# State-space, convolution and gated mixing followed by a routed expert layer

A Trainium2 kernel in raw Bass, and a series of changes to it. Each change is traced through the code, then its result is given.

One SBUF tensor `arena` holds the SBUF data at fixed float32 column offsets, and `pb` is PSUM with its eight banks of 512 columns. Each engine runs its own program, and named semaphores order them: `Chain` waits for an engine's own finished operations, while `slot_full` and `block_done` hand three weight slots between the loads and the tensor engine. In a loop of `KC` = 8 turns Pool builds the rotation tables `er`, `ei` and `dec`, the tensor engine fills banks 4 and 5, ACT copies them out, and DVE rotates and scans. For routing, twelve transposed blocks of `xn` pass through banks 6, 7, 0 and 1 into `XNT`, and DVE picks two experts per token. A loop over 32 experts follows, with a narrow or a wide path chosen by each expert's token count.

## The inputs

The reference program's inputs, by name, type and shape:

~~~text
x_prompt: float32 [1, 256, 2048]
x_sample: float32 [1, 32, 2048]
state_ssm_re: float32 [1, 1, 64, 64]
state_ssm_im: float32 [1, 1, 64, 64]
cache_conv: float32 [1, 1, 30, 1024]
norm_mix_g: float32 [1, 2048]
w_in: float32 [1, 2048, 7168]
lam_re: float32 [1, 64, 64]
lam_im: float32 [1, 64, 64]
log_dt: float32 [1, 64]
b_re: float32 [1, 64, 64, 16]
b_im: float32 [1, 64, 64, 16]
c_re: float32 [1, 64, 16, 64]
c_im: float32 [1, 64, 16, 64]
d_skip: float32 [1, 64, 16]
w_ssm_glu: float32 [1, 1024, 4096]
conv_w: float32 [1, 31, 1024]
conv_b: float32 [1, 1024]
conv_ln_g: float32 [1, 1024]
conv_ln_b: float32 [1, 1024]
w_conv_out: float32 [1, 1024, 2048]
w_out: float32 [1, 2048, 2048]
norm_ffn_g: float32 [1, 2048]
w_router_group: float32 [1, 2048, 4]
b_router_group: float32 [1, 4]
w_router_expert: float32 [1, 2048, 32]
b_router_expert: float32 [1, 32]
w_exp_gate: float32 [1, 32, 2048, 256]
w_exp_up: float32 [1, 32, 2048, 256]
w_exp_down: float32 [1, 32, 256, 2048]
norm_final_g: float32 [2048]
~~~

## The kernel

This version passes the check below. Parts that the changes do not touch are left out, as marked.

~~~python
import math
from contextlib import ExitStack
import concourse.bass as bass
from concourse import mybir
from concourse.alu_op_type import AluOpType as ALU
F32 = mybir.dt.float32
I32 = mybir.dt.int32
ACT = mybir.ActivationFunctionType
AX = mybir.AxisListType.X
P = 128
D = 2048
KD = D // P
DC = 1024
KC = DC // P
TP, TS = 256, 32
N = TP + TS
TOK, NT = 96, N // 96
G, PS, HC = 64, 64, 16
PAIRS = G // 2
QP = 4
TAPS = 31
PAD = TAPS - 1
VW = PAD + TP + PAD + TS
CW = VW - PAD
SMP = PAD + TP
EXPERTS, EG, EPG, FE = 32, 4, 8, 256
SLOTS = 2 * N
NARROW, WIDE = 64, N
XW_COLS = 800
assert SLOTS - (NARROW + 1) + WIDE <= XW_COLS
EPS = 1e-6
ROUND = 12582912.0
# ... lines 33 to 35 left out
SLOT = 4096
class Slots:
    def __init__(self):
        self.fills = [0, 0, 0]
    def use(self, slot):
        self.fills[slot] += 1
        return self.fills[slot] - 1
    def loop(self, plan, turns):
        first = [self.fills[s] for s in plan]
        for s in plan:
            self.fills[s] += turns
        assert len(set(plan)) == len(plan)
        return first
class Chain:
    def __init__(self, eng, sem):
        self.eng, self.sem, self.n, self.turn = eng, sem, 0, 0
    def __call__(self, ins):
        self.n += 1
        ins.then_inc(self.sem, 1)
        self.eng.wait_ge(self.sem, self.turn + self.n)
    def enter(self, i, per_turn):
        self.turn, self.start, self.per_turn = i * per_turn, self.n, per_turn
    def leave(self, turns):
        assert self.n - self.start == self.per_turn, self.n - self.start
        self.n = self.start + turns * self.per_turn
        self.turn = 0
def build(nc, i_, o_, xt_dram, slots_dram):
    ctx = ExitStack()
    with ctx:
        arena = ctx.enter_context(nc.sbuf_tensor("arena", [P, 53000], F32))
        pb = ctx.enter_context(nc.psum_tensor("pb", [P, 8, 512], F32))
        made = {}
        def sem(name):
            if name not in made:
                made[name] = ctx.enter_context(nc.semaphore(name))
            return made[name]
        def at(off, *shape, rows=P):
            size = math.prod(shape)
            v = arena[0:rows, off:off + size]
            if len(shape) == 2:
                v = v.rearrange("p (a b) -> p a b", b=shape[1])
            if len(shape) == 3:
                v = v.rearrange("p (a b c) -> p a b c", b=shape[1], c=shape[2])
            return v
        RING = [s * SLOT for s in range(3)]
        IDENT, ONES, CV, TRI = 12288, 12416, 12544, 13016
        WR, RB = 13112, 13688
        FO = 13828
        S1F = 14340
        IDX = 14352
        CNTI, OFFI = 14364, 14396
        MAG, INJ = 14428, 14460
        FIN = 14524
        PAR = 14652
        REV = 14660
        XN, SG, UT, VP, ALLW = 14888, 19496, 28712, 31016, 33800
        XRI, E, DEC, W, T = 37896, 40200, 42504, 43656, 45960
        ACC, UCUR, BCUR, CCUR = 47112, 47430, 47718, 47974
        EL, SBT = 48230, 50278
        PT = 50278
        XNAT = 37896
        XT = SG
        ROWS, LD, BR, CR, CACHE = 44400, 44912, 44928, 45952, 46976
        SPA = 37896
        BBP, CPAD = 40200, 42248
        VOUT = SG + 4608
        YB, MU = 33800, 36104
        SBT2, SQ, MT, HT = 37896, 39048, 42504, 47392
        XNT, OH, GW, TMP, XG, Y = 19496, 25640, 27368, 29096, 30824, 14888
        GATE, XW, IOT, HID, RT = 43624, 44424, 44424, 45448, 45448
        HN, GF, YG = 30824, 36968, 14888
# ... lines 107 to 116 left out
        def cols(w, c0, width):
            return w[:, bass.ds(c0, width)].rearrange("(k p) c -> p k c", p=P)
        def slot_view(s, width):
            return ring[s].rearrange("p (k c) -> p k c", c=width)
        U_PLAN = [0, 1, 2, 0]
        V_PLAN, G_PLAN, GLU_PLAN, CO_PLAN, WO_PLAN, EXP_PLAN = [2, 1], [0, 1], [2, 0], [1, 2], [0, 1], [2, 0, 1]
        plan = Slots()
        u_fill = [plan.use(s) for s in U_PLAN]
        v_fill = plan.loop(V_PLAN, 4)
        g_fill = plan.loop(G_PLAN, 8)
        glu_fill = plan.loop(GLU_PLAN, 4)
        co_fill = plan.loop(CO_PLAN, 2)
        wo_fill = plan.loop(WO_PLAN, 4)
        exp_fill = plan.loop(EXP_PLAN, EXPERTS)
        def first_slot(eng, e, wide):
            return eng.value_load(at(OFFI, EXPERTS, rows=1).bitcast(I32)[0:1, bass.ds(e, 1)], min_val=0,
                                  max_val=SLOTS - (NARROW + 1) if wide else SLOTS)
        @block.sync
        def _(sp):
            slots = Slots()
            def load(s, fill, src, width):
                sp.wait_ge(sem(f"block_done{s}"), fill)
                sp.dma_start(slot_view(s, width), src).then_inc(sem(f"slot_full{s}"), 16)
            x_p, x_s = i_["x_prompt"][0], i_["x_sample"][0]
# ... lines 141 to 180 left out
            f = slots.loop([2, 0, 1], EXPERTS)
            sp.wait_ge(sem("block_done1"), exp_fill[2])
            with sp.Fori(0, EXPERTS) as e:
                load(2, f[0] + e, gate[bass.ds(e, 1)].rearrange("e (k p) c -> p (e k) c", p=P), FE)
# ... lines 185 to 193 left out
            for j in range(NT):
                sp.wait_ge(sem("y_done"), j + 1)
                if j < 2:
                    sp.dma_start(o_["y_prompt"][0, j * TOK:(j + 1) * TOK, :], o[:, j, 0, :]).then_inc(sem("out_sp"), 16)
                else:
                    sp.dma_start(o_["y_prompt"][0, 192:256, :], o[0:64, j, 0, :]).then_inc(sem("out_sp"), 16)
                    sp.dma_start(o_["y_sample"][0], o[64:96, j, 0, :]).then_inc(sem("out_sp"), 16)
            sp.wait_ge(sem("out_sp"), 64)
        @block.gpsimd
        def _(po):
            chain = Chain(po, sem("po_chain"))
            po.memset(ident, 0.0).then_inc(sem("po_chain"), 1)
            po.memset(tri, 1.0).then_inc(sem("po_chain"), 1)
            po.memset(ones, 1.0).then_inc(sem("consts"), 1)
            chain.n += 2
            po.wait_ge(sem("po_chain"), 2)
            po.affine_select(out=ident, in_=ident, compare_op=ALU.not_equal, fill=1.0, base=0,
                             pattern=[[-1, P]], channel_multiplier=1).then_inc(sem("consts"), 1)
            po.affine_select(out=tri, in_=tri, compare_op=ALU.is_gt, fill=0.0, base=0,
                             pattern=[[1, TOK]], channel_multiplier=-1).then_inc(sem("consts"), 1)
            po.iota(at(REV, EXPERTS).bitcast(I32), pattern=[[-1, EXPERTS]], base=EXPERTS,
                    channel_multiplier=0).then_inc(sem("consts"), 1)
            po.iota(at(PAR, 1).bitcast(I32), pattern=[[0, 1]], base=0,
                    channel_multiplier=1).then_inc(sem("consts"), 1)
            po.memset(vp[:, :, 0:PAD], 0.0).then_inc(sem("vp_pad"), 1)
            po.wait_ge(sem("v_done"), 4)
            po.wait_ge(sem("prep_done"), 1)
            dec = at(DEC, QP, N)
            chain(po.memset(dec, 0.0))
            elr, eli = at(EL, PAIRS, 16), at(EL + 512, PAIRS, 16)
            ehr, ehi = at(EL + 1024, PAIRS, 16), at(EL + 1536, PAIRS, 16)
            er, ei = at(E, QP, N), at(E + QP * N, QP, N)
            pt, pt2 = at(PT, QP, 16, 16), at(PT + 1024, QP, 16, 16)
            er4 = er[:, :, 0:TP].rearrange("p q (a b) -> p q a b", b=16)
            ei4 = ei[:, :, 0:TP].rearrange("p q (a b) -> p q a b", b=16)
            po.wait_ge(sem("w_free"), 1)
            with po.Fori(0, KC) as i:
                chain.enter(i, 4)
                hi = [t[:, bass.ds(i * QP, QP), :].unsqueeze(3).to_broadcast([P, QP, 16, 16]) for t in (ehr, ehi)]
                lo = [t[:, bass.ds(i * QP, QP), :].unsqueeze(2).to_broadcast([P, QP, 16, 16]) for t in (elr, eli)]
                po.wait_ge(sem("rot_done"), i)
                po.tensor_tensor(er4, hi[0], lo[0], ALU.mult)
                po.tensor_tensor(pt, hi[1], lo[1], ALU.mult).then_inc(sem("po_chain"), 1)
                po.tensor_tensor(ei4, hi[0], lo[1], ALU.mult)
                po.tensor_tensor(pt2, hi[1], lo[0], ALU.mult).then_inc(sem("po_chain"), 1)
                chain.n += 2
                po.wait_ge(sem("po_chain"), chain.turn + chain.n)
                po.tensor_tensor(er4, er4, pt, ALU.subtract).then_inc(sem("po_chain"), 1)
                po.tensor_tensor(ei4, ei4, pt2, ALU.add).then_inc(sem("po_chain"), 1)
                chain.n += 2
                po.wait_ge(sem("po_chain"), chain.turn + chain.n)
                one = ones[:, 0:TS].unsqueeze(1).to_broadcast([P, QP, TS])
                po.tensor_tensor(er[:, :, TP:N], er[:, :, 0:TS], one, ALU.mult).then_inc(sem("tab_ready"), 1)
                po.tensor_tensor(ei[:, :, TP:N], ei[:, :, 0:TS], one, ALU.mult).then_inc(sem("tab_ready"), 1)
                mag = at(MAG, PAIRS)[:, bass.ds(i * QP, QP)].unsqueeze(2)
                po.tensor_copy(dec[:, :, 1:TP], mag.to_broadcast([P, QP, TP - 1])).then_inc(sem("tab_ready"), 1)
                po.tensor_copy(dec[:, :, TP + 1:N], mag.to_broadcast([P, QP, TS - 1])).then_inc(sem("tab_ready"), 1)
            chain.leave(KC)
            po.wait_ge(sem("block_done1"), wo_fill[1] + 4)
            po.iota(at(IOT, SLOTS, rows=TOK).bitcast(I32), pattern=[[1, SLOTS]], base=0,
                    channel_multiplier=0).then_inc(sem("iota_done"), 1)
            xg = at(XG, KD, XW_COLS)
            po.memset(xg[:, :, SLOTS:XW_COLS], 0.0).then_inc(sem("xg_pad"), 1)
            po.memset(at(GATE, XW_COLS)[:, SLOTS:XW_COLS], 0.0).then_inc(sem("xg_pad"), 1)
            po.wait_ge(sem("xg_act"), KD)
            po.wait_ge(sem("xg_dve"), KD)
            po.wait_ge(sem("route_done"), 1)
            with po.Fori(0, EXPERTS) as e:
                off = po.value_load(at(OFFI, EXPERTS, rows=1).bitcast(I32)[0:1, bass.ds(e, 1)],
                                    min_val=0, max_val=SLOTS)
                po.wait_ge(sem("block_done0"), exp_fill[1] + e)
                po.tensor_copy(at(XW, KD, NARROW), xg[:, :, bass.ds(off, NARROW)]).then_inc(sem("xw_ready"), 1)
            po.wait_ge(sem("slots_out"), 16 * (SLOTS // TOK))
            idx = at(IDX, 2, NT, rows=TOK).bitcast(I32)
            yg = at(YG, NT, 2, D, rows=TOK)
            for j in range(NT):
                for r in range(2):
                    po.indirect_dma_start(
                        out=yg[:, j, r, :], out_offset=None, in_=slots_dram[:, :],
                        in_offset=bass.IndirectOffsetOnAxis(ap=idx[:, r, j:j + 1], axis=0),
                    ).then_inc(sem(f"rows_in{j}"), 16)
        @block.tensor
        def _(pe):
            slots = Slots()
            def mm(out, lhsT, rhs, first, last):
                return pe.matmul(out, lhsT, rhs, start=first, stop=last)
            def products(s, fill, kt, width, rhs, outs, each=None):
                pe.wait_ge(sem(f"slot_full{s}"), (fill + 1) * 16)
                w = slot_view(s, width)
                for c, out in enumerate(outs):
                    for k in range(kt):
                        last = mm(out, w[:, k, c * P:(c + 1) * P], rhs[:, k, :], k == 0, k == kt - 1)
                last.then_inc(sem(f"block_done{s}"), 1)
                return last
            pe.wait_ge(sem("consts"), 5)
            pe.wait_ge(sem("rows_in"), 16 * 12)
            pe.wait_ge(sem("dt_rows"), 1)
            o = 0
            for n, r in enumerate((P, TOK, 124, 124)):
                last = pe.transpose(pb[:, 4, o:o + r], at(ROWS + n * P, P, rows=r), ident[0:r, 0:r])
                o += r
            last.then_inc(sem("cv_t"), 1)
            pe.wait_ge(sem("bc_in"), 16 * 5)
            for c in range(KC):
                last = pe.transpose(pb[:, 6, c * PAD:(c + 1) * PAD], at(CACHE, KC, P, rows=PAD)[:, c, :],
                                    ident[0:PAD, 0:PAD])
            last.then_inc(sem("cache_t"), 1)
            pe.wait_ge(sem("x_in"), 64)
            nat = arena[0:TOK, XNAT:XNAT + NT * D].rearrange(
                "p (j k c) -> p j k c", j=NT, c=P)
            for m in range(KD // 2):
                b = 2 * (m % 2)
                if m >= 2:
                    pe.wait_ge(sem("xt_act" if m % 2 == 0 else "xt_dve"), m // 2)
                for kk in range(2):
                    for j in range(NT):
# ... lines 310 to 312 left out
            def column_sums(src, bank, kt, width, ready, out, per_wait=1):
                for k in range(kt):
                    if k % per_wait == 0:
                        pe.wait_ge(ready[0], ready[1] + k // per_wait + 1)
                    last = mm(pb[:, bank, 0:width], ones, src[:, k, 0:width], k == 0, k == kt - 1)
                last.then_inc(out, 1)
# ... lines 319 to 357 left out
            with pe.Fori(0, KC) as i:
                pe.wait_ge(sem("cur_ready"), i + 1)
                for q in range(QP):
                    for h in range(2):
                        pe.wait_ge(sem(f"x_out{h}"), i * QP + q)
                        last = mm(pb[:, 4 + h, 0:N], at(BCUR, 2, P)[32 * q:32 * q + 32, h, :],
                                  at(UCUR, N)[32 * q:32 * q + 32, :], True, True)
# ... lines 365 to 374 left out
                last.then_inc(sem("c_done"), 1)
            pe.wait_ge(sem("rot_done"), KC)
            for n in range(4):
                last = pe.transpose(pb[0:PAIRS, 5, n * P:(n + 1) * P], at(FIN, 4, PAIRS)[:, n, :], ident)
# ... lines 379 to 403 left out
            pe.wait_ge(sem("glub_out"), 4)
            f = slots.loop([1, 2], 2)
            with pe.Fori(0, 2) as i:
                for t in range(2):
                    pe.wait_ge(sem(f"co_out{t}"), i)
                    products(1 + t, f[t] + i, KC, 512, at(YB, KC, N), [pb[:, 4 * t + c, 0:N] for c in range(4)])
            pe.wait_ge(sem("co_out0"), 2)
            pe.wait_ge(sem("co_out1"), 2)
            f = slots.loop([0, 1], 4)
            pe.wait_ge(sem("m_done"), 1)
            with pe.Fori(0, 4) as i:
                for t in range(2):
                    pe.wait_ge(sem(f"wo_out{t}"), i)
                    products(t, f[t] + i, KD, 256, mt, [pb[:, 2 * t + c, 0:N] for c in range(2)])
            column_sums(xn, 4, KD, N, (sem("sq2"), 0), sem("ms2"), per_wait=4)
            pe.wait_ge(sem("xn2_ready"), KD)
            wr = at(WR, KD, EG + EXPERTS)
            pe.wait_ge(sem("wr_in"), 64)
            for j in range(NT):
                for k in range(KD):
                    last = mm(pb[0:TOK, 5, j * 36:(j + 1) * 36], xn[:, k, j * TOK:(j + 1) * TOK], wr[:, k, :],
                              k == 0, k == KD - 1)
            last.then_inc(sem("logits"), 1)
            for n in range(NT * 4):
                j, g = divmod(n, 4)
                b = (6, 7, 0, 1)[n % 4]
                if n >= 4:
                    pe.wait_ge(sem("xnt_act"), n - 3)
                elif n >= 2:
                    pe.wait_ge(sem("wo_out0"), 4)
                for c in range(4):
                    last = pe.transpose(pb[0:TOK, b, c * P:(c + 1) * P], xn[:, 4 * g + c, j * TOK:(j + 1) * TOK], ident)
                last.then_inc(sem("xnt_t"), 1)
            a = at(RT + 600, NT, EXPERTS, rows=TOK)
            pe.wait_ge(sem("assigned"), 1)
            for j in range(NT):
                for jj in range(j + 1):
                    mm(pb[0:TOK, 2, j * 32:(j + 1) * 32], tri if jj == j else ones[0:TOK, 0:TOK], a[:, jj, :],
                       jj == 0, jj == j)
            for j in range(NT):
                last = mm(pb[:, 3, 0:32], ones[0:TOK, :], a[:, j, :], j == 0, j == NT - 1)
            last.then_inc(sem("ranks"), 1)
            pe.wait_ge(sem("xnt_act"), NT * 4)
            pe.wait_ge(sem("onehot"), 1)
            xnt = at(XNT, NT, D, rows=TOK)
            for k in range(KD):
                for h in range(2):
                    b = 4 + 2 * (k % 2) + h
                    if k >= 2:
                        pe.wait_ge(sem("xg_act" if h == 0 else "xg_dve"), k - 1)
                    for j in range(NT):
                        last = mm(pb[:, b, 0:N], xnt[:, j, k * P:(k + 1) * P],
# ... lines 456 to 458 left out
            for h in range(2):
                for j in range(NT):
                    last = mm(pb[:, h, 0:N], ones[0:TOK, :], at(GW, NT, SLOTS, rows=TOK)[:, j, h * N:(h + 1) * N],
                              j == 0, j == NT - 1)
            last.then_inc(sem("gate_mm"), 1)
# ... lines 464 to 469 left out
            with pe.Fori(0, EXPERTS) as e:
                cnt = pe.value_load(at(CNTI, EXPERTS, rows=1).bitcast(I32)[0:1, bass.ds(e, 1)], min_val=0, max_val=N)
                def expert(wide):
# ... lines 473 to 493 left out
                    for c in range(KD):
                        if wide:
                            out = pb[:, c % 2 if c < 8 else 2 + c % 2, 0:WIDE]
                            if c % 8 >= 2:
                                pe.wait_ge(sem("down_act" if c < 8 else "down_dve"), e * 8 + c % 8 - 1)
                        else:
                            out = pb[:, 2 * (c // 8), (c % 8) * NARROW:(c % 8 + 1) * NARROW]
# ... lines 501 to 512 left out
            for n in range(4 * (SLOTS // TOK + NT)):
                s, g = divmod(n, 4)
                if n >= 8:
                    pe.wait_ge(sem("row_act" if n % 2 == 0 else "row_dve"), n // 2 - 3)
                for c in range(4):
                    if s < SLOTS // TOK:
# ... lines 519 to 525 left out
        def _(act):
            def row(tile, at_row, name, pattern="(r c) -> r c", c=P):
                src = i_[name]
                while len(src.shape) > 1:
                    src = src.rearrange("a b -> (a b)") if len(src.shape) == 2 else src[0] if src.shape[0] == 1 else src.rearrange(
                        "a b c -> (a b c)") if len(src.shape) == 3 else src
                n = src.shape[0] // P
                act.dma_start(at(ROWS + tile * P, P)[at_row:at_row + n, :], src.rearrange("(r c) -> r c", c=P))\
                    .then_inc(sem("rows_in"), 16)
# ... lines 535 to 546 left out
            for t in range(2):
                act.dma_start(at(ROWS + (2 + t) * P, P, rows=124), cw[124 * t:124 * t + 124, :]).then_inc(sem("rows_in"), 16)
            act.dma_start(at(CACHE, DC, rows=PAD), i_["cache_conv"][0, 0]).then_inc(sem("bc_in"), 16)
            for h, name in enumerate(("b_re", "b_im")):
                act.dma_start(at(BR + 512 * h, PAIRS, HC), i_[name][0].rearrange("(r g) p h -> (g p) r h", g=2))\
                    .then_inc(sem("bc_in"), 16)
            for h, name in enumerate(("c_re", "c_im")):
                act.dma_start(at(CR + 512 * h, KC, PS), i_[name][0].rearrange("(t g) h p -> (g h) t p", g=8))\
                    .then_inc(sem("bc_in"), 16)
            wr = at(WR, KD, EG + EXPERTS)
            act.dma_start(wr[:, :, 0:EG], i_["w_router_group"][0].rearrange("(k p) c -> p k c", p=P)).then_inc(sem("wr_in"), 16)
            act.dma_start(wr[:, :, EG:EG + EXPERTS], i_["w_router_expert"][0].rearrange("(k p) c -> p k c", p=P)).then_inc(sem("wr_in"), 16)
            rb = at(RB, EG + EXPERTS, rows=TOK)
            act.dma_start(rb[:, 0:EG], i_["b_router_group"][0:1, :].to_broadcast([TOK, EG])).then_inc(sem("wr_in"), 16)
            act.dma_start(rb[:, EG:EG + EXPERTS], i_["b_router_expert"][0:1, :].to_broadcast([TOK, EXPERTS])).then_inc(sem("wr_in"), 16)
            act.wait_ge(sem("cv_t"), 1)
            act.activation(cv, pb[:, 4, 0:472], ACT.Copy).then_inc(sem("cv_out"), 1)
# ... lines 564 to 569 left out
            def squares(src, n_ready, out):
                for g in range(4):
                    n_ready(g)
                    act.activation(xn[:, 4 * g:4 * g + 4, :], src[:, 4 * g:4 * g + 4, :], ACT.Square).then_inc(out, 1)
            def xt_ready(g):
                act.wait_ge(sem("xt_act"), g + 1)
                act.wait_ge(sem("xt_dve"), g + 1)
# ... lines 577 to 602 left out
            act.wait_ge(sem("vout_copied"), 2)
            act.dma_start(o_["conv_p"][0, 0], arena[0:PAD, VOUT:VOUT + DC]).then_inc(sem("vout"), 16)
            act.dma_start(o_["conv_s"][0, 0], arena[0:PAD, VOUT + DC:VOUT + 2 * DC]).then_inc(sem("vout"), 16)
            act.wait_ge(sem("vout"), 32)
            act.wait_ge(sem("w_free"), 1)
            act.wait_ge(sem("allw_out"), KC)
            xr, xi = at(XRI, QP, N), at(XRI + QP * N, QP, N)
            with act.Fori(0, KC) as i:
                act.wait_ge(sem("x_done0"), i * QP)
                act.wait_ge(sem("x_done1"), i * QP)
                act.activation(at(UCUR, N), ut[:, bass.ds(i, 1), :], ACT.Copy)
                act.activation(at(BCUR, 256), at(ALLW, KC, 512)[:, bass.ds(i, 1), 0:256], ACT.Copy).then_inc(sem("cur_ready"), 1)
                act.wait_ge(sem("rot_done"), i)
                for q in range(QP):
                    for h in range(2):
                        act.wait_ge(sem(f"x_done{h}"), i * QP + q + 1)
                        act.activation((xr, xi)[h][:, q, :], pb[:, 4 + h, 0:N], ACT.Copy).then_inc(sem(f"x_out{h}"), 1)
                for t in range(2):
# ... lines 621 to 635 left out
            def glu_gates(half):
                with act.Fori(0, 2) as i:
                    act.wait_ge(sem("block_done0"), glu_fill[1] + i + 1 + 2 * half)
                    act.wait_ge(sem("glu_m"), i + 2 * half)
                    act.activation(at(SBT2, 4, N), pb[:, 4:8, 0:N], ACT.Sigmoid).then_inc(sem("glub_out"), 1)
# ... lines 641 to 646 left out
            act.activation(at(SQ, KC, CW), vp[:, :, 0:CW], ACT.Sigmoid).then_inc(sem("z_sig"), 1)
            glu_gates(1)
            def ht_ready(g):
                act.wait_ge(sem("wo_out0"), g + 1)
                act.wait_ge(sem("wo_out1"), g + 1)
            squares(ht, ht_ready, sem("sq2"))
            act.wait_ge(sem("v2"), 1)
            act.activation(at(RT + N, N), at(RT, N), ACT.Sqrt).then_inc(sem("sd2"), 1)
            act.wait_ge(sem("xn2_ready"), KD)
            for n in range(NT * 4):
                j, g = divmod(n, 4)
                act.wait_ge(sem("xnt_t"), n + 1)
                act.activation(at(XNT, NT, D, rows=TOK)[:, j, g * 512:(g + 1) * 512], pb[0:TOK, (6, 7, 0, 1)[n % 4], :],
                               ACT.Copy).then_inc(sem("xnt_act"), 1)
            act.wait_ge(sem("rt_g"), 1)
            act.activation(at(RT + 120, 12, rows=TOK), at(RT + 108, 12, rows=TOK), ACT.Exp).then_inc(sem("rt_ge"), 1)
            act.wait_ge(sem("rt_d"), 1)
            act.activation(at(RT + 156, 3, rows=TOK), at(RT + 153, 3, rows=TOK), ACT.Exp).then_inc(sem("rt_de"), 1)
            xg = at(XG, KD, XW_COLS)
# ... lines 666 to 672 left out
            with act.Fori(0, EXPERTS) as e:
                cnt = act.value_load(at(CNTI, EXPERTS, rows=1).bitcast(I32)[0:1, bass.ds(e, 1)], min_val=0, max_val=N)
                def expert(wide):
                    width = WIDE if wide else NARROW
                    off = first_slot(act, e, wide)
                    act.wait_ge(sem("block_done2"), exp_fill[0] + e + 1)
                    src = pb[:, 4:6, 0:WIDE] if wide else pb[:, 4, 0:2 * NARROW].rearrange("p (c n) -> p c n", n=NARROW)
                    act.activation(at(HID, 2, WIDE)[:, :, 0:width], src, ACT.Sigmoid).then_inc(sem("sig_done"), 1)
# ... lines 681 to 693 left out
            def row_place(n):
                s, g = divmod(n, 4)
                if s < SLOTS // TOK:
                    return arena[0:TOK, s * D + g * 512:s * D + (g + 1) * 512]
                return arena[0:TOK, HN + (s - SLOTS // TOK) * D + g * 512:HN + (s - SLOTS // TOK) * D + (g + 1) * 512]
# ... lines 699 to 701 left out
            gf = at(GF, D, rows=TOK)
            act.dma_start(gf, i_["norm_final_g"].unsqueeze(0).to_broadcast([TOK, D])).then_inc(sem("gf_in"), 16)
            yg = at(YG, NT, 2, D, rows=TOK)
            for j in range(NT):
# ... lines 706 to 712 left out
        def _(dve):
# ... lines 714 to 718 left out
            for m in range(1, KD // 2, 2):
                dve.wait_ge(sem("xt_t"), m + 1)
                v.tensor_copy(xt[:, 2 * m:2 * m + 2, :], pb[:, 2:4, 0:N]).then_inc(sem("xt_dve"), 1)
            def root(total, size, var, scale, v_sem, sd_sem, extra=None):
                vv, sd, tt = var
                chain(v.tensor_scalar(vv, total, scale, EPS, ALU.mult, ALU.add))
                v_sem_ins = v.tensor_copy(tt, vv)
                v_sem_ins.then_inc(v_sem, 1)
                dve.wait_ge(sd_sem[0], sd_sem[1])
                chain(v.reciprocal(sd, sd))
                chain(v.tensor_tensor(tt, sd, sd, ALU.mult))
                chain(v.tensor_tensor(tt, tt, vv, ALU.mult))
                chain(v.tensor_scalar(tt, tt, -0.5, 1.5, ALU.mult, ALU.add))
                chain(v.tensor_tensor(sd, sd, tt, ALU.mult))
                return sd
# ... lines 734 to 781 left out
            par_i = at(PAR, 1).bitcast(I32)
            dve.wait_ge(sem("consts"), 5)
            dve.wait_ge(sem("bc_in"), 16 * 5)
            first = v.memset(at(EL, 2048), 0.0)
            chain(first)
# ... lines 787 to 837 left out
            with dve.Fori(0, KC) as i:
                chain.enter(i, 48)
                def turn(dst, a1, b1, a2, b2, op):
                    v.tensor_tensor(dst, a1, b1, ALU.mult).then_inc(sem("dve_chain"), 1)
                    chain.n += 1
                    chain(v.tensor_tensor(tt, a2, b2, ALU.mult))
                    chain(v.tensor_tensor(dst, dst, tt, op))
                dve.wait_ge(sem("x_out0"), i * QP + QP)
                dve.wait_ge(sem("x_out1"), i * QP + QP)
                dve.wait_ge(sem("tab_ready"), i * 4 + 4)
                dve.wait_ge(sem("c_done"), i)
                turn(wr_, xr, er, xi, ei, ALU.add)
# ... lines 850 to 853 left out
                for h in range(2):
                    v.tensor_tensor_scan(flat(XRI + h * QP * N), flat(DEC), flat(W + h * QP * N), 0.0, ALU.mult, ALU.add)\
                        .then_inc(sem("dve_chain"), 1)
                    chain.n += 1
                dve.wait_ge(sem("dve_chain"), chain.turn + chain.n)
                turn(wr_, xr, er, xi, ei, ALU.subtract)
                turn(wi_, xi, er, xr, ei, ALU.add)
                for h, ww in enumerate((wr_, wi_)):
                    ins = v.tensor_scalar(fin[:, :, h, bass.ds(i * QP, QP)], ww[:, :, TP - 1:N:TS].rearrange("p q t -> p t q"),
                                          1.0, None, ALU.mult)
                    ins.then_inc(sem("h_ready" if h else "dve_chain"), 1)
                chain.n += 1
                dve.wait_ge(sem("h_ready"), i + 1)
                src = vp[:, bass.ds(i, 1), :]
                a1 = acc.unsqueeze(1)
                def wk(k):
                    return cv[:, bass.ds(i + (c_cw + k * KC), 1)]
                v.memset(at(PAR + 3, 1), 0.0).then_inc(sem("rot_done"), 1)
                chain(v.tensor_scalar(a1, src[:, :, 0:CW], wk(0), cv[:, bass.ds(i + c_cb, 1)], ALU.mult, ALU.add))
                for k in range(1, TAPS):
# ... lines 874 to 888 left out
            def glu_products(half):
                with dve.Fori(0, 2) as i:
# ... lines 891 to 897 left out
                    chain.n += 1
                    dve.wait_ge(sem("dve_chain"), chain.turn + chain.n)
                    v.memset(at(PAR + 5, 1), 0.0).then_inc(sem("glu_m"), 1)
                chain.leave(2)
# ... lines 902 to 919 left out
            v.tensor_tensor(yb[:, :, 0:TP], vp[:, :, 0:TP], sq[:, :, 0:TP], ALU.mult)
            v.tensor_tensor(yb[:, :, TP:N], vp[:, :, SMP:CW], sq[:, :, SMP:CW], ALU.mult).then_inc(sem("yb_done"), 1)
            glu_products(1)
            with dve.Fori(0, 2) as i:
# ... lines 924 to 931 left out
            chain.leave(2)
            v.memset(at(PAR + 4, 1), 0.0).then_inc(sem("m_done"), 1)
            dve.wait_ge(sem("ht_in"), 16)
            with dve.Fori(0, 4) as i:
# ... lines 936 to 945 left out
            def rt(off, *shape):
                return at(RT + off, *shape, rows=TOK)
            def bc(x, n):
                return x.unsqueeze(2).to_broadcast([TOK, NT, n])
# ... lines 950 to 959 left out
            def best(x, n, m, e, onehot):
                chain(v.tensor_reduce(m, x, AX, ALU.max))
                chain(v.tensor_tensor(e, x, bc(m, n), ALU.is_equal))
                chain(v.tensor_tensor(e, e, rev[:, 0:n].unsqueeze(1).to_broadcast([TOK, NT, n]), ALU.mult))
                chain(v.tensor_reduce(wm, e, AX, ALU.max))
                chain(v.tensor_tensor(onehot, e, bc(wm, n), ALU.is_equal))
            dve.wait_ge(sem("logits"), 1)
            dve.wait_ge(sem("wr_in"), 64)
            chain(v.tensor_tensor(lg, pb[0:TOK, 5, 0:108].rearrange("p (j c) -> p j c", c=36),
                                  at(RB, 36, rows=TOK).unsqueeze(1).to_broadcast([TOK, NT, 36]), ALU.add))
            best(lg[:, :, 0:EG], EG, gm, eq4, eq4)
            v.tensor_tensor(gl, lg[:, :, 0:EG], bc(gm, EG), ALU.subtract).then_inc(sem("rt_g"), 1)
            chain(v.tensor_copy(msk.rearrange("p j (g e) -> p j g e", e=EPG), eq4.unsqueeze(3).to_broadcast([TOK, NT, EG, EPG])))
            chain(v.tensor_tensor(lm, lg[:, :, EG:36], msk, ALU.mult))
            chain(v.tensor_scalar(msk, msk, 1e30, 1e30, ALU.mult, ALU.subtract))
            chain(v.tensor_tensor(lm, lm, msk, ALU.add))
            best(lm, 32, v1, eq, o1)
            chain(v.scalar_tensor_tensor(lm, o1, -3e38, lm, ALU.mult, ALU.add))
            best(lm, 32, v2, eq, o2)
            v.tensor_tensor(dif, v2, v1, ALU.subtract).then_inc(sem("rt_d"), 1)
            v.tensor_tensor(a, o1, o2, ALU.add).then_inc(sem("assigned"), 1)
            dve.wait_ge(sem("rt_ge"), 1)
            chain(v.tensor_reduce(pg, ex, AX, ALU.add))
            dve.wait_ge(sem("rt_de"), 1)
            chain(v.tensor_scalar(w1, ed, 1.0, None, ALU.add))
            chain(v.tensor_tensor(w1, w1, pg, ALU.mult))
            chain(v.reciprocal(w1, w1))
            chain(v.tensor_tensor(w2, w1, ed, ALU.mult))
            chain(v.memset(one32, 1.0))
            dve.wait_ge(sem("ranks"), 1)
            chain(v.tensor_tensor_scan(incl, one32, pb[:, 3, 0:32], 0.0, ALU.mult, ALU.add))
            chain(v.tensor_tensor(off, incl, pb[:, 3, 0:32], ALU.subtract))
            v.tensor_copy(at(CNTI, 32, rows=1).bitcast(I32), pb[0:1, 3, 0:32])
            chain(v.tensor_copy(at(OFFI, 32, rows=1).bitcast(I32), at(RT + 900, 32, rows=1)))
            v.memset(at(PAR + 4, 1), 0.0).then_inc(sem("route_ints"), 1)
            chain(v.tensor_tensor(sl, pb[0:TOK, 2, 0:96].rearrange("p (j c) -> p j c", c=32),
                                  at(RT + 900, 32, rows=TOK).unsqueeze(1).to_broadcast([TOK, NT, 32]), ALU.add))
            sf = at(S1F, 2, NT, rows=TOK)
            for n, o in enumerate((o1, o2)):
# ... lines 999 to 1002 left out
            for j in range(NT):
                chain(v.tensor_scalar(tmp[:, j, :], iot, sf[:, 0, j:j + 1], None, ALU.is_equal))
                chain(v.scalar_tensor_tensor(oh[:, j, :], iot, sf[:, 1, j:j + 1], tmp[:, j, :], ALU.is_equal, ALU.add))
            v.memset(at(PAR + 4, 1), 0.0).then_inc(sem("onehot"), 1)
# ... lines 1007 to 1021 left out
            with dve.Fori(0, EXPERTS) as e:
# ... lines 1023 to 1025 left out
                def expert(wide):
# ... lines 1027 to 1034 left out
                    chain(v.tensor_tensor(t, t, at(GATE, XW_COLS)[:, bass.ds(off_e, width)].unsqueeze(1).to_broadcast([P, 2, width]), ALU.mult))
                    dve.wait_ge(sem("block_done0"), exp_fill[1] + e + 1)
                    v.tensor_tensor(h, upp, t, ALU.mult).then_inc(sem("hid_done"), 1)
                    if wide:
                        for c in range(8, KD):
                            dve.wait_ge(sem("down_done"), e * KD + c + 1)
                            v.tensor_scalar(y[:, c, bass.ds(off_e, WIDE)], pb[:, 2 + c % 2, 0:WIDE], 1.0, None, ALU.mult).then_inc(sem("down_dve"), 1)
                    else:
                        dve.wait_ge(sem("down_done"), e * KD + KD)
                        v.tensor_scalar(y[:, 8:KD, bass.ds(off_e, NARROW)], pb[:, 2, :].rearrange("p (c n) -> p c n", n=NARROW),
                                        1.0, None, ALU.mult).then_inc(sem("down_dve"), 8)
                with dve.If(cnt < NARROW + 1):
                    expert(False)
# ... lines 1048 to 1050 left out
            def row_place(n):
                s, g = divmod(n, 4)
                if s < SLOTS // TOK:
                    return arena[0:TOK, s * D + g * 512:s * D + (g + 1) * 512]
                return arena[0:TOK, HN + (s - SLOTS // TOK) * D + g * 512:HN + (s - SLOTS // TOK) * D + (g + 1) * 512]
# ... lines 1056 to 1078 left out
_OUTS = {
# ... lines 1080 to 1083 left out
def kernel(**inputs):
# ... lines 1085 to 1089 left out
    for name, a in inputs.items():
        a = np.ascontiguousarray(a)
        arrays["in_" + name] = a
        ins[name] = nc.dram_tensor("in_" + name, a.shape, mybir.dt.from_np(a.dtype), kind="ExternalInput").ap()
    for name, shape in _OUTS.items():
        outs[name] = nc.dram_tensor("out_" + name, shape, F32, kind="ExternalOutput").ap()
    xt_dram = nc.dram_tensor("xt_keep", (P, KD * N), F32, kind="Internal").ap()
    slots_dram = nc.dram_tensor("slot_rows", (SLOTS, D), F32, kind="Internal").ap()
# ... lines 1098 to 1101 left out
~~~

## The check

Each version is built for the chip and then run in the instruction-level simulator with its race detector on. The run must end, and the outputs must be finite and agree with the reference within bounds. A version can fail by a data race (a PSUM bank conflict among them), a semaphore race, a deadlock, NaN or inf, wrong values, a read of memory that it has not written, or a refusal by the build. The simulator fills memory that was never written with NaN and refuses most reads of bytes that still belong to an earlier tile.

## Change 1, to the kernel above

~~~diff
--- before.py
+++ after.py
@@ -228,23 +228,20 @@
             ei4 = ei[:, :, 0:TP].rearrange("p q (a b) -> p q a b", b=16)
             po.wait_ge(sem("w_free"), 1)
             with po.Fori(0, KC) as i:
-                chain.enter(i, 4)
+                chain.enter(i, 6)
                 hi = [t[:, bass.ds(i * QP, QP), :].unsqueeze(3).to_broadcast([P, QP, 16, 16]) for t in (ehr, ehi)]
                 lo = [t[:, bass.ds(i * QP, QP), :].unsqueeze(2).to_broadcast([P, QP, 16, 16]) for t in (elr, eli)]
                 po.wait_ge(sem("rot_done"), i)
-                po.tensor_tensor(er4, hi[0], lo[0], ALU.mult)
-                po.tensor_tensor(pt, hi[1], lo[1], ALU.mult).then_inc(sem("po_chain"), 1)
-                po.tensor_tensor(ei4, hi[0], lo[1], ALU.mult)
-                po.tensor_tensor(pt2, hi[1], lo[0], ALU.mult).then_inc(sem("po_chain"), 1)
-                chain.n += 2
-                po.wait_ge(sem("po_chain"), chain.turn + chain.n)
-                po.tensor_tensor(er4, er4, pt, ALU.subtract).then_inc(sem("po_chain"), 1)
-                po.tensor_tensor(ei4, ei4, pt2, ALU.add).then_inc(sem("po_chain"), 1)
-                chain.n += 2
-                po.wait_ge(sem("po_chain"), chain.turn + chain.n)
-                one = ones[:, 0:TS].unsqueeze(1).to_broadcast([P, QP, TS])
-                po.tensor_tensor(er[:, :, TP:N], er[:, :, 0:TS], one, ALU.mult).then_inc(sem("tab_ready"), 1)
-                po.tensor_tensor(ei[:, :, TP:N], ei[:, :, 0:TS], one, ALU.mult).then_inc(sem("tab_ready"), 1)
+                po.tensor_tensor(er4, hi[0], lo[0], ALU.mult).then_inc(sem("po_chain"), 1)
+                chain.n += 1
+                chain(po.tensor_tensor(pt, hi[1], lo[1], ALU.mult))
+                chain(po.tensor_tensor(er4, er4, pt, ALU.subtract))
+                po.tensor_tensor(ei4, hi[0], lo[1], ALU.mult).then_inc(sem("po_chain"), 1)
+                chain.n += 1
+                chain(po.tensor_tensor(pt, hi[1], lo[0], ALU.mult))
+                chain(po.tensor_tensor(ei4, ei4, pt, ALU.add))
+                po.tensor_copy(er[:, :, TP:N], er[:, :, 0:TS]).then_inc(sem("tab_ready"), 1)
+                po.tensor_copy(ei[:, :, TP:N], ei[:, :, 0:TS]).then_inc(sem("tab_ready"), 1)
                 mag = at(MAG, PAIRS)[:, bass.ds(i * QP, QP)].unsqueeze(2)
                 po.tensor_copy(dec[:, :, 1:TP], mag.to_broadcast([P, QP, TP - 1])).then_inc(sem("tab_ready"), 1)
                 po.tensor_copy(dec[:, :, TP + 1:N], mag.to_broadcast([P, QP, TS - 1])).then_inc(sem("tab_ready"), 1)
~~~

The Pool loop now builds `er4` and then `ei4` through the single scratch `pt`, with six chained increments per turn instead of four, and copies the `TP:N` tails with `tensor_copy`. Two things are to be checked: whether each write of `pt` starts only after the last reader of its former contents has finished, and whether the `po_chain` increments of every turn match `chain.enter(i, 6)`.

Before the loop `po_chain` stands at 3: two memsets and `chain(po.memset(dec, 0.0))`. Turn i then waits for 6i + 5 after the first product into `pt`, 6i + 6 after the `er4` subtraction, 6i + 8 after the second product and 6i + 9 after the `ei4` addition. The subtraction is the only reader of the first contents, and the second product is issued behind 6i + 6. The addition is the only reader of the second contents, and the next turn's first product is issued behind 6i + 9. Every later write of `pt` therefore follows its last reader's completion, and the first stands behind the same waits as before.

Two `chain.n += 1` lines and four `chain(...)` calls make six increments, so the assertion in `leave` sees 6 and `leave` sets `n` to 3 + 48.

The tail copies read `er[:, :, 0:TS]` and `ei[:, :, 0:TS]`, both finished at 6i + 9. They raise `tab_ready` twice and the `dec` copies twice more, which meets DVE's `i * 4 + 4`. The `rot_done` wait still precedes each overwriting of the tables.

Verdict: it passes the check.

Result: the version passed the check.

## Change 2, to the kernel above

~~~diff
--- before.py
+++ after.py
@@ -293,7 +293,6 @@
                 last = pe.transpose(pb[:, 4, o:o + r], at(ROWS + n * P, P, rows=r), ident[0:r, 0:r])
                 o += r
             last.then_inc(sem("cv_t"), 1)
-            pe.wait_ge(sem("bc_in"), 16 * 5)
             for c in range(KC):
                 last = pe.transpose(pb[:, 6, c * PAD:(c + 1) * PAD], at(CACHE, KC, P, rows=PAD)[:, c, :],
                                     ident[0:PAD, 0:PAD])
@@ -410,7 +409,6 @@
             pe.wait_ge(sem("co_out0"), 2)
             pe.wait_ge(sem("co_out1"), 2)
             f = slots.loop([0, 1], 4)
-            pe.wait_ge(sem("m_done"), 1)
             with pe.Fori(0, 4) as i:
                 for t in range(2):
                     pe.wait_ge(sem(f"wo_out{t}"), i)
@@ -418,7 +416,6 @@
             column_sums(xn, 4, KD, N, (sem("sq2"), 0), sem("ms2"), per_wait=4)
             pe.wait_ge(sem("xn2_ready"), KD)
             wr = at(WR, KD, EG + EXPERTS)
-            pe.wait_ge(sem("wr_in"), 64)
             for j in range(NT):
                 for k in range(KD):
                     last = mm(pb[0:TOK, 5, j * 36:(j + 1) * 36], xn[:, k, j * TOK:(j + 1) * TOK], wr[:, k, :],
@@ -428,7 +425,7 @@
                 j, g = divmod(n, 4)
                 b = (6, 7, 0, 1)[n % 4]
                 if n >= 4:
-                    pe.wait_ge(sem("xnt_act"), n - 3)
+                    pe.wait_ge(sem("xnt_act" if n % 2 == 0 else "xnt_dve"), n // 2 - 1)
                 elif n >= 2:
                     pe.wait_ge(sem("wo_out0"), 4)
                 for c in range(4):
@@ -443,7 +440,8 @@
             for j in range(NT):
                 last = mm(pb[:, 3, 0:32], ones[0:TOK, :], a[:, j, :], j == 0, j == NT - 1)
             last.then_inc(sem("ranks"), 1)
-            pe.wait_ge(sem("xnt_act"), NT * 4)
+            pe.wait_ge(sem("xnt_act"), 6)
+            pe.wait_ge(sem("xnt_dve"), 6)
             pe.wait_ge(sem("onehot"), 1)
             xnt = at(XNT, NT, D, rows=TOK)
             for k in range(KD):
@@ -653,7 +651,7 @@
             act.wait_ge(sem("v2"), 1)
             act.activation(at(RT + N, N), at(RT, N), ACT.Sqrt).then_inc(sem("sd2"), 1)
             act.wait_ge(sem("xn2_ready"), KD)
-            for n in range(NT * 4):
+            for n in range(0, NT * 4, 2):
                 j, g = divmod(n, 4)
                 act.wait_ge(sem("xnt_t"), n + 1)
                 act.activation(at(XNT, NT, D, rows=TOK)[:, j, g * 512:(g + 1) * 512], pb[0:TOK, (6, 7, 0, 1)[n % 4], :],
@@ -986,6 +984,11 @@
             chain(v.reciprocal(w1, w1))
             chain(v.tensor_tensor(w2, w1, ed, ALU.mult))
             chain(v.memset(one32, 1.0))
+            for n in range(1, NT * 4, 2):
+                j, g = divmod(n, 4)
+                dve.wait_ge(sem("xnt_t"), n + 1)
+                v.tensor_copy(at(XNT, NT, D, rows=TOK)[:, j, g * 512:(g + 1) * 512], pb[0:TOK, (6, 7, 0, 1)[n % 4], :])\
+                    .then_inc(sem("xnt_dve"), 1)
             dve.wait_ge(sem("ranks"), 1)
             chain(v.tensor_tensor_scan(incl, one32, pb[:, 3, 0:32], 0.0, ALU.mult, ALU.add))
             chain(v.tensor_tensor(off, incl, pb[:, 3, 0:32], ALU.subtract))
~~~

The change drops the tensor engine's waits on `bc_in`, `m_done` and `wr_in`, and splits the `XNT` evacuations between ACT and DVE with a new semaphore `xnt_dve`. Two things are to be checked: whether `CACHE` has landed before its transposes without the `bc_in` wait, and whether the waits on `xnt_t`, `xnt_act`, `xnt_dve` and `rt_ge` let all three engines advance.

`CACHE` is filled by a DMA that ACT issues with `bc_in` += 16; the loads of `BR` and `CR` bring the total to 80. Before the transposes of `at(CACHE, KC, P, rows=PAD)` the tensor engine now waits only for `consts` 5, `rows_in` 192 and `dt_rows` 1. `rows_in` counts loads into `ROWS`, and the `CACHE` load is issued behind all twelve of them. The Trainium skill's DMA page says that completion is not FIFO per issuing engine and that only the full increment means landed data; `rows_in` 192 comes wholly from loads issued before the `CACHE` load and shows nothing of it. The first `CACHE` transpose can read bytes still being written, a data race.

For `XNT`, DVE's copies stand behind `dve.wait_ge(sem("rt_ge"), 1)`, and ACT raises `rt_ge` only after its whole even-numbered loop. After transposes 0 to 4, `xnt_t` is 5. At n = 5 the tensor engine waits for `xnt_dve` 1, ACT at n = 6 for `xnt_t` 7, and DVE for `rt_ge`. That circle is a second fault, a deadlock. The `CACHE` transposes stand far earlier in the tensor engine's program, so the race is met first.

Verdict: it fails with a data race.

Result: the version failed with a data race.

~~~text
RaceCondition: Single-core race (core 0)
READ(arena) without proper synchronization with prior op WRITE(arena) that updates bc_in to 16, but this READ only waited on bc_in >= 0. The prior op is SDMA packets on HWDGE queue of Activation (qActDynamicHW) engines 0,1,2,3,4,5,6,7,8,9,10,11,12,13,14 (#13 on engine 0).
Prior Instruction I-2132 : ACT DMACopy out=[dt.float32@arena_set+46976:[[53000, 30], [1, 1024]]] in=[dt.float32@in_cache_conv_set:[[1024, 30], [1, 1024]]] queue=qActDynamicHW mode=Copy oob_is_err=True cce_op=AluOpType.bypass single_packet=False ant_dge_precooked=True  update:S[bc_in]+=16
[cut]
~~~

## Change 3, on top of change 1

~~~diff
--- before.py
+++ after.py
@@ -47,12 +47,14 @@
         assert len(set(plan)) == len(plan)
         return first
 class Chain:
-    def __init__(self, eng, sem):
-        self.eng, self.sem, self.n, self.turn = eng, sem, 0, 0
+    def __init__(self, eng, sem, apart=None):
+        self.eng, self.sem, self.n, self.turn, self.apart = eng, sem, 0, 0, apart
     def __call__(self, ins):
         self.n += 1
         ins.then_inc(self.sem, 1)
         self.eng.wait_ge(self.sem, self.turn + self.n)
+        if not isinstance(self.turn, int) and self.apart is not None:
+            self.eng.wait_ge(self.apart, 1)
     def enter(self, i, per_turn):
         self.turn, self.start, self.per_turn = i * per_turn, self.n, per_turn
     def leave(self, turns):
@@ -62,7 +64,7 @@
 def build(nc, i_, o_, xt_dram, slots_dram):
     ctx = ExitStack()
     with ctx:
-        arena = ctx.enter_context(nc.sbuf_tensor("arena", [P, 53000], F32))
+        arena = ctx.enter_context(nc.sbuf_tensor("arena", [P, 52000], F32))
         pb = ctx.enter_context(nc.psum_tensor("pb", [P, 8, 512], F32))
         made = {}
         def sem(name):
@@ -128,6 +130,9 @@
         co_fill = plan.loop(CO_PLAN, 2)
         wo_fill = plan.loop(WO_PLAN, 4)
         exp_fill = plan.loop(EXP_PLAN, EXPERTS)
+        def wait_apart(eng, name, value):
+            eng.wait_ge(sem(name), value)
+            eng.wait_ge(sem("consts"), 1)
         def first_slot(eng, e, wide):
             return eng.value_load(at(OFFI, EXPERTS, rows=1).bitcast(I32)[0:1, bass.ds(e, 1)], min_val=0,
                                   max_val=SLOTS - (NARROW + 1) if wide else SLOTS)
@@ -201,7 +206,7 @@
             sp.wait_ge(sem("out_sp"), 64)
         @block.gpsimd
         def _(po):
-            chain = Chain(po, sem("po_chain"))
+            chain = Chain(po, sem("po_chain"), apart=sem("consts"))
             po.memset(ident, 0.0).then_inc(sem("po_chain"), 1)
             po.memset(tri, 1.0).then_inc(sem("po_chain"), 1)
             po.memset(ones, 1.0).then_inc(sem("consts"), 1)
@@ -223,7 +228,7 @@
             elr, eli = at(EL, PAIRS, 16), at(EL + 512, PAIRS, 16)
             ehr, ehi = at(EL + 1024, PAIRS, 16), at(EL + 1536, PAIRS, 16)
             er, ei = at(E, QP, N), at(E + QP * N, QP, N)
-            pt, pt2 = at(PT, QP, 16, 16), at(PT + 1024, QP, 16, 16)
+            pt = at(PT, QP, 16, 16)
             er4 = er[:, :, 0:TP].rearrange("p q (a b) -> p q a b", b=16)
             ei4 = ei[:, :, 0:TP].rearrange("p q (a b) -> p q a b", b=16)
             po.wait_ge(sem("w_free"), 1)
@@ -231,7 +236,7 @@
                 chain.enter(i, 6)
                 hi = [t[:, bass.ds(i * QP, QP), :].unsqueeze(3).to_broadcast([P, QP, 16, 16]) for t in (ehr, ehi)]
                 lo = [t[:, bass.ds(i * QP, QP), :].unsqueeze(2).to_broadcast([P, QP, 16, 16]) for t in (elr, eli)]
-                po.wait_ge(sem("rot_done"), i)
+                wait_apart(po, "rot_done", i)
                 po.tensor_tensor(er4, hi[0], lo[0], ALU.mult).then_inc(sem("po_chain"), 1)
                 chain.n += 1
                 chain(po.tensor_tensor(pt, hi[1], lo[1], ALU.mult))
@@ -258,7 +263,7 @@
             with po.Fori(0, EXPERTS) as e:
                 off = po.value_load(at(OFFI, EXPERTS, rows=1).bitcast(I32)[0:1, bass.ds(e, 1)],
                                     min_val=0, max_val=SLOTS)
-                po.wait_ge(sem("block_done0"), exp_fill[1] + e)
+                wait_apart(po, "block_done0", exp_fill[1] + e)
                 po.tensor_copy(at(XW, KD, NARROW), xg[:, :, bass.ds(off, NARROW)]).then_inc(sem("xw_ready"), 1)
             po.wait_ge(sem("slots_out"), 16 * (SLOTS // TOK))
             idx = at(IDX, 2, NT, rows=TOK).bitcast(I32)
@@ -290,7 +295,6 @@
                 last = pe.transpose(pb[:, 4, o:o + r], at(ROWS + n * P, P, rows=r), ident[0:r, 0:r])
                 o += r
             last.then_inc(sem("cv_t"), 1)
-            pe.wait_ge(sem("bc_in"), 16 * 5)
             for c in range(KC):
                 last = pe.transpose(pb[:, 6, c * PAD:(c + 1) * PAD], at(CACHE, KC, P, rows=PAD)[:, c, :],
                                     ident[0:PAD, 0:PAD])
@@ -407,7 +411,6 @@
             pe.wait_ge(sem("co_out0"), 2)
             pe.wait_ge(sem("co_out1"), 2)
             f = slots.loop([0, 1], 4)
-            pe.wait_ge(sem("m_done"), 1)
             with pe.Fori(0, 4) as i:
                 for t in range(2):
                     pe.wait_ge(sem(f"wo_out{t}"), i)
@@ -415,7 +418,6 @@
             column_sums(xn, 4, KD, N, (sem("sq2"), 0), sem("ms2"), per_wait=4)
             pe.wait_ge(sem("xn2_ready"), KD)
             wr = at(WR, KD, EG + EXPERTS)
-            pe.wait_ge(sem("wr_in"), 64)
             for j in range(NT):
                 for k in range(KD):
                     last = mm(pb[0:TOK, 5, j * 36:(j + 1) * 36], xn[:, k, j * TOK:(j + 1) * TOK], wr[:, k, :],
@@ -425,7 +427,7 @@
                 j, g = divmod(n, 4)
                 b = (6, 7, 0, 1)[n % 4]
                 if n >= 4:
-                    pe.wait_ge(sem("xnt_act"), n - 3)
+                    pe.wait_ge(sem("xnt_act" if n % 2 == 0 else "xnt_dve"), n // 2 - 1)
                 elif n >= 2:
                     pe.wait_ge(sem("wo_out0"), 4)
                 for c in range(4):
@@ -440,7 +442,8 @@
             for j in range(NT):
                 last = mm(pb[:, 3, 0:32], ones[0:TOK, :], a[:, j, :], j == 0, j == NT - 1)
             last.then_inc(sem("ranks"), 1)
-            pe.wait_ge(sem("xnt_act"), NT * 4)
+            pe.wait_ge(sem("xnt_act"), 6)
+            pe.wait_ge(sem("xnt_dve"), 6)
             pe.wait_ge(sem("onehot"), 1)
             xnt = at(XNT, NT, D, rows=TOK)
             for k in range(KD):
@@ -650,7 +653,7 @@
             act.wait_ge(sem("v2"), 1)
             act.activation(at(RT + N, N), at(RT, N), ACT.Sqrt).then_inc(sem("sd2"), 1)
             act.wait_ge(sem("xn2_ready"), KD)
-            for n in range(NT * 4):
+            for n in range(0, NT * 4, 2):
                 j, g = divmod(n, 4)
                 act.wait_ge(sem("xnt_t"), n + 1)
                 act.activation(at(XNT, NT, D, rows=TOK)[:, j, g * 512:(g + 1) * 512], pb[0:TOK, (6, 7, 0, 1)[n % 4], :],
@@ -983,6 +986,11 @@
             chain(v.reciprocal(w1, w1))
             chain(v.tensor_tensor(w2, w1, ed, ALU.mult))
             chain(v.memset(one32, 1.0))
+            for n in range(1, NT * 4, 2):
+                j, g = divmod(n, 4)
+                dve.wait_ge(sem("xnt_t"), n + 1)
+                v.tensor_copy(at(XNT, NT, D, rows=TOK)[:, j, g * 512:(g + 1) * 512], pb[0:TOK, (6, 7, 0, 1)[n % 4], :])\
+                    .then_inc(sem("xnt_dve"), 1)
             dve.wait_ge(sem("ranks"), 1)
             chain(v.tensor_tensor_scan(incl, one32, pb[:, 3, 0:32], 0.0, ALU.mult, ALU.add))
             chain(v.tensor_tensor(off, incl, pb[:, 3, 0:32], ALU.subtract))
~~~

The change adds `consts` waits after register-valued Pool waits, removes `pt2`, shrinks `arena`, drops the `bc_in`, `m_done` and `wr_in` waits, and splits the `XNT` copies between ACT and DVE. Two things are to be checked: whether `xnt_t`, `xnt_dve` and `rt_ge` are reached in an order that lets every engine advance, and whether `CACHE` has landed before it is transposed.

The tensor engine's transpose n = 5 waits for `xnt_dve` 1. DVE raises `xnt_dve` in copies placed behind `dve.wait_ge(sem("rt_ge"), 1)`. ACT raises `rt_ge` with the Exp after its loop over n = 0, 2, ..., 10. Transposes 0 to 4 leave `xnt_t` at 5, and ACT's turn n = 6 needs 7. The tensor engine waits for DVE, DVE for ACT, and ACT for the tensor engine, so this part of the diff holds a deadlock.

An earlier fault stands near the front of the tensor engine's program. ACT issues the load of `at(CACHE, DC, rows=PAD)` with `bc_in` += 16. The waits left before the `CACHE` transposes are `consts` 5, `rows_in` 192 and `dt_rows` 1. `rows_in` belongs to the `ROWS` loads, all issued before this one, and an earlier transfer's full count does not show that a later one has landed. The added `consts` waits are on Pool and order nothing here. The first transpose into bank 6 reads `CACHE` unordered against its load: a data race, met long before routing.

Verdict: it fails with a data race.

Result: the version failed with a data race.

~~~text
RaceCondition: Single-core race (core 0)
READ(arena) without proper synchronization with prior op WRITE(arena) that updates bc_in to 16, but this READ only waited on bc_in >= 0. The prior op is SDMA packets on HWDGE queue of Activation (qActDynamicHW) engines 0,1,2,3,4,5,6,7,8,9,10,11,12,13,14 (#13 on engine 0).
Prior Instruction I-2146 : ACT DMACopy out=[dt.float32@arena_set+46976:[[52000, 30], [1, 1024]]] in=[dt.float32@in_cache_conv_set:[[1024, 30], [1, 1024]]] queue=qActDynamicHW mode=Copy oob_is_err=True cce_op=AluOpType.bypass single_packet=False ant_dge_precooked=True  update:S[bc_in]+=16
[cut]
~~~
